# A change to a kernel

A Trainium2 kernel in Tile. Each change is traced through the code before it is run; then its result is given, and at the end why.

## The inputs

From the reference program:

~~~python
D_MODEL = 2048
BATCH = 1
SEQ = 256
DEPTH = 2
HEAD_DIM = 128
GRID_W = 64
BLOCK = 128
EPS = 1e-6
NEG_INF = -1e30
NA_HEADS = 8
NA_WIN_R = 8
NA_WIN_C = 16
GQ_HEADS = 8
GKV_HEADS = 2
ROPE_BASE = 10000.0
DIL_GROUPS = ((128, 1), (512, 4), (2048, 16))
DIL_HEADS_PER_GROUP = 4
DIL_HEADS = 12
ALIBI_MAX_EXP = 8.0
WA = NA_HEADS * HEAD_DIM
WB_Q = GQ_HEADS * HEAD_DIM
WB_KV = GKV_HEADS * HEAD_DIM
WC = DIL_HEADS * HEAD_DIM
WC_OUT = DIL_HEADS_PER_GROUP * HEAD_DIM
SPLIT_SIZES = (WA, WA, WA, WB_Q, WB_KV, WB_KV, WC, WC, WC, WA, WB_Q, WC_OUT, 3 * D_MODEL)
N_IN = WA * 4 + WB_Q * 2 + WB_KV * 2 + WC * 3 + WC_OUT + 3 * D_MODEL
kernel_name = "hybrid_gated_parallel_encoder"
_drawn_inputs = setup_inputs
def setup_inputs(seed: int = 0) -> dict:
    key = jax.random.key(seed)
    ks = jax.random.split(key, 12)
    f32 = jnp.float32
    return {
        "x": jax.random.normal(ks[0], (BATCH, SEQ, D_MODEL), f32),
        "pre_norm_g": 1.0 + 0.02 * jax.random.normal(ks[1], (DEPTH, D_MODEL), f32),
        "w_in": jax.random.normal(ks[2], (DEPTH, D_MODEL, N_IN), f32) * D_MODEL ** -0.5,
        "b_gate": 0.1 * jax.random.normal(ks[3], (DEPTH, 3 * D_MODEL), f32),
        "q_norm_g": 1.0 + 0.02 * jax.random.normal(ks[4], (DEPTH, HEAD_DIM), f32),
        "k_norm_g": 1.0 + 0.02 * jax.random.normal(ks[5], (DEPTH, HEAD_DIM), f32),
        "rpb": 0.1 * jax.random.normal(ks[6], (DEPTH, NA_HEADS, 2 * NA_WIN_R - 1, 2 * NA_WIN_C - 1), f32),
        "w_branch_a": jax.random.normal(ks[7], (DEPTH, WA, D_MODEL), f32) * WA ** -0.5,
        "w_branch_b": jax.random.normal(ks[8], (DEPTH, WB_Q, D_MODEL), f32) * WB_Q ** -0.5,
        "w_branch_c": jax.random.normal(ks[9], (DEPTH, WC_OUT, D_MODEL), f32) * WC_OUT ** -0.5,
        "w_out": jax.random.normal(ks[10], (DEPTH, D_MODEL, D_MODEL), f32) * D_MODEL ** -0.5,
        "post_norm_g": 1.0 + 0.02 * jax.random.normal(ks[11], (DEPTH, D_MODEL), f32),
    }
def setup_inputs(seed=0):
    import zlib
    import numpy as np
    out = dict(_drawn_inputs(seed))
    spreads = {}
    factors = {'q_norm_g': 8.0, 'k_norm_g': 8.0}
    for name, (base, spread) in spreads.items():
        noise = np.random.default_rng([zlib.crc32(name.encode()), seed]).standard_normal(out[name].shape)
        drawn = base * np.exp(spread * noise) if base else spread * noise
        out[name] = __import__('jax').numpy.asarray(drawn.astype(out[name].dtype))
    for name, factor in factors.items():
        out[name] = (out[name] * factor).astype(out[name].dtype)
    return out
~~~

## The kernel

This version passes the check below.

~~~python
from collections import deque
from contextlib import ExitStack
import numpy as np
import concourse.bass as bass
import concourse.tile as tile
from concourse import mybir
from concourse._compat import with_exitstack
F32 = mybir.dt.float32
FR = mybir.dt.float32r
BF16 = mybir.dt.bfloat16
I32 = mybir.dt.int32
AF = mybir.ActivationFunctionType
ALU = mybir.AluOpType
AX = mybir.AxisListType
PSUM = bass.MemoryType.PSUM
DEPTH, SEQ, DM, HD = 2, 256, 2048, 128
P = 128
GRID_W = 64
EPS = 1e-6
SCALE = HD ** -0.5
NEG = -1e30
WARM = 11
N_U = 46
LA_RAW, LA_HI, LA_LO = 6, 3, 2
LAG = 6
class Blk:
    def __init__(self, w, nk, stat, evac, pre=None):
        self.w, self.nk, self.stat, self.evac, self.pre = w, nk, stat, evac, pre
        self.nc = nk // 2
        self.lag = False
        self.far = False
        self.before = {}
        self.after = {}
    def at(self, when, key, f):
        getattr(self, when).setdefault(key, []).append(f)
@with_exitstack
def trunk(ctx, tc, x, xT, wpack, wbr_a, wbr_b, wbr_c, wout, pre_g, qk_g, bgate, post_g, abias,
          ident_d, rope_d, dist_d, x1, out):
    nc = tc.nc
    const = ctx.enter_context(tc.tile_pool(name="const", bufs=1))
    up = ctx.enter_context(tc.tile_pool(name="up", bufs=N_U))
    work = ctx.enter_context(tc.tile_pool(name="work", bufs=2))
    small = ctx.enter_context(tc.tile_pool(name="small", bufs=4))
    mm = ctx.enter_context(tc.tile_pool(name="mm", bufs=4, space=PSUM))
    aux = ctx.enter_context(tc.tile_pool(name="aux", bufs=1, space=PSUM))
    ctx.enter_context(tc.manual_schedule())
    def U(name, shape, dt=F32):
        return up.tile([P] + shape, dt, name=name, tag="u")
    def f32(ap):
        return ap.bitcast(F32)
    def pair(name, shape):
        return U(name + "h", shape, FR), U(name + "l", shape, FR)
    X = {}
    def load_x(l, nb):
        src = x if l == 0 else x1
        t = U("x", [2, 512])
        nc.sync.dma_start(out=t, in_=src[:, :, nb * 512:(nb + 1) * 512].rearrange("t p n -> p t n"))
        X[nb] = t
    gpre = const.tile([P, DEPTH * 16], F32, name="gpre")
    ident = const.tile([P, P], F32, name="ident")
    rope_c = const.tile([P, 2, 2, P], F32, name="rope_c")
    mhalf = const.tile([P, 8], F32, name="mhalf")
    nc.gpsimd.memset(mhalf, -0.5)
    nc.scalar.activation(mhalf[:, 0:1], mhalf[:, 0:1], AF.Copy)
    warm = U("warm", [2, 512], BF16)
    nc.vector.memset(warm, 0.0)
    wps = mm.tile([P, 512], F32, name="acc")
    for _ in range(WARM):
        nc.tensor.matmul(wps, lhsT=warm[:, 0, 0:P], rhs=warm[:, 1], start=True, stop=True)
    evq, light, heavy, active = deque(), deque(), deque(), []
    flow = dict(cool=0, hold=True, slot=0, split=9)
    def later(g):
        light.append((flow["slot"], g))
    def step(g):
        return next(g, "end") != "end"
    def slot():
        n = 2
        flow["slot"] += 1
        while evq and n and not flow["hold"]:
            if not step(evq[0]):
                evq.popleft()
            n -= 1
        for g in list(active):
            if not step(g):
                active.remove(g)
        if light and light[0][0] < flow["slot"]:
            g = light.popleft()[1]
            if step(g):
                active.append(g)
        elif heavy and not flow["cool"]:
            cool, g = heavy.popleft()
            flow["cool"] = cool
            if step(g):
                active.append(g)
        flow["cool"] = max(0, flow["cool"] - 1)
    def rsqrt(v, n):
        y = small.tile([P, n], F32, name="rs_y")
        nc.gpsimd.tensor_tensor(out=y, in0=v, in1=mhalf[:, :n], op=ALU.pow)
        return y
    def split(src, h, lo, scale=1.0):
        nc.scalar.activation(h, src, AF.Copy, scale=scale)
        if isinstance(scale, float) and scale == 1.0:
            nc.vector.tensor_tensor(out=lo, in0=src, in1=f32(h), op=ALU.subtract)
        else:
            nc.vector.scalar_tensor_tensor(lo, src, scale, f32(h), op0=ALU.mult, op1=ALU.subtract)
    def four_T(src):
        tp = aux.tile([P, 4, P], F32, name="tp", bufs=2)
        for j in range(4):
            nc.tensor.transpose(tp[:, j, :], src(j), ident)
        return tp
    def mm3(out_, lhs, rhs, first, last):
        (lh, ll), (rh, rl) = lhs, rhs
        nc.tensor.matmul(out_, lhsT=lh, rhs=rh, start=first, stop=False)
        nc.tensor.matmul(out_, lhsT=lh, rhs=rl, start=False, stop=False)
        nc.tensor.matmul(out_, lhsT=ll, rhs=rh, start=False, stop=last)
    stream = []
    st = dict(raw=0, hi=0, lo=0, done=-1)
    RAW, HI, LO = {}, {}, {}
    def emit_raw(i):
        b, kc = stream[i]
        if kc == 0 and b.pre:
            b.pre()
        t = U("raw", [2, 512])
        src = b.w[kc].rearrange("p (k n) -> p k n", k=2)
        if i < 2:
            for k in range(2):
                nc.sync.dma_start(out=t[:, k], in_=src[:, k])
        else:
            nc.sync.dma_start(out=t, in_=src)
        RAW[i] = t
    def emit_hi(i, ks=(slice(0, 2),)):
        HI[i] = U("wh", [2, 512], FR)
        for k in ks:
            nc.scalar.copy(HI[i][:, k], RAW[i][:, k])
    def emit_lo(i, ks=(slice(0, 2),)):
        LO[i] = U("wl", [2, 512], FR)
        for k in ks:
            nc.vector.tensor_tensor(out=LO[i][:, k], in0=RAW[i][:, k], in1=f32(HI[i][:, k]), op=ALU.subtract)
        del RAW[i]
    def ahead(i):
        n = len(stream)
        b = stream[i][0]
        la, room = (8, 13) if b.far else (0, 6)
        for key, la, room, f in (("raw", max(LA_RAW, la + 3), 99, emit_raw),
                                 ("hi", max(LA_HI, la + 1), room, emit_hi),
                                 ("lo", max(LA_LO, la), room - 1, emit_lo)):
            most = 9 if key == "raw" else flow["split"]
            while most and st[key] < min(i + 1 + la, n, st["done"] + 1 + room):
                f(st[key])
                st[key] += 1
                most -= 1
    def run_half(i, T, ps):
        b, kc = stream[i]
        wh, wl = HI[i], LO[i]
        c = slice(T * P, (T + 1) * P)
        for k in range(2):
            kt = kc * 2 + k
            h, lo, j = b.stat(kt)
            mm3(ps, (h[:, j, c], lo[:, j, c]), (wh[:, k], wl[:, k]), kt == 0, kt == b.nk - 1)
        if T == 1:
            del HI[i], LO[i]
            st["done"] = i
    prev = {}
    def layer(l):
        blocks = []
        HT, YT, MT, SZ = {}, {}, {}, {}
        S = {}
        QT, KT, V = {}, {}, {}
        before = dict(prev)
        def sq_step(nb, T):
            if "ss0" not in S:
                S["ss0"] = small.tile([P, 2, 4], F32, name="ss0", bufs=2)
            junk = work.tile([P, 512], F32, name="junk", bufs=1)
            nc.scalar.activation(junk, X[nb][:, T], AF.Square, accum_out=S["ss0"][:, T, nb:nb + 1])
        def stats():
            v = small.tile([P, 2], F32, name="v0")
            nc.vector.tensor_reduce(out=v, in_=S["ss0"], axis=AX.X, op=ALU.add)
            nc.vector.tensor_scalar(v, v, 1.0 / DM, EPS, op0=ALU.mult, op1=ALU.add)
            y = rsqrt(v, 2)
            r = small.tile([P, 4, 2], F32, name="rsx", bufs=2)
            nc.vector.tensor_copy(r[:, 0], y)
            nc.vector.tensor_scalar(r[:, 1], y, SCALE, None, op0=ALU.mult)
            nc.vector.tensor_scalar(r[:, 2], y, 0.5, None, op0=ALU.mult)
            nc.vector.scalar_tensor_tensor(r[:, 3], y, 1.0 / HD, y, op0=ALU.mult, op1=ALU.mult)
            for i, key in enumerate(("rs", "rss", "rsh", "rs2")):
                S[key] = [r[:, i, T:T + 1] for T in range(2)]
            S["rsh2"] = r[:, 2]
            flow["hold"] = False
        def gain(kt):
            return gpre[:, l * 16 + kt:l * 16 + kt + 1]
        def ht_x(nb, js):
            t = S["xT", nb]
            if nb not in HT:
                HT[nb] = pair("hT", [4, 256])
            for j in js:
                split(t[:, j], HT[nb][0][:, j], HT[nb][1][:, j], scale=gain(nb * 4 + j))
        def ht_psum(nb, T):
            if nb not in HT:
                HT[nb] = pair("hT", [4, 256])
            h, lo = HT[nb]
            tp = four_T(lambda j: X[nb][:, T, j * P:(j + 1) * P])
            c = slice(T * P, (T + 1) * P)
            t = work.tile([P, 4, P], F32, name="s", bufs=2)
            g = gpre[:, l * 16 + nb * 4:l * 16 + nb * 4 + 4]
            for j in range(4):
                nc.scalar.activation(t[:, j], tp[:, j], AF.Copy, scale=g[:, j:j + 1])
            split(t, h[:, :, c], lo[:, :, c])
        def stat_h(kt):
            h, lo = HT[kt // 4]
            return h, lo, kt % 4
        def stat_y(ub):
            def f(kt):
                h, lo = YT[ub[kt // 4]]
                return h, lo, kt % 4
            return f
        def stat_m(kt):
            h, lo = MT[kt // 4]
            return h, lo, kt % 4
        def proj(nb, evac, pre=None):
            b = Blk([wpack[l, nb, kc] for kc in range(8)], 16, stat_h, evac, pre)
            blocks.append(b)
            return b
        def tr_job(dst, tok, T, n=4):
            tp = aux.tile([P, 4, P], F32, name="tp", bufs=2)
            for j in range(n):
                nc.tensor.transpose(tp[:, j, :], tok[:, T, j * P:(j + 1) * P], ident)
            c = slice(T * P, (T + 1) * P)
            if isinstance(dst, tuple):
                split(tp[:, 0:n], dst[0][:, 0:n, c], dst[1][:, 0:n, c])
            else:
                nc.scalar.copy(dst[:, 0:n, c], tp[:, 0:n])
            yield
        def evac_qk(store, key, which, two):
            tok = {}
            def f(T, ps):
                if T == 0:
                    tok[0] = U("tok", [2, 512])
                    store[key] = pair("qk", [4, 256]) if two else U("qkT", [4, 256])
                nc.scalar.activation(tok[0][:, T], ps, AF.Copy, scale=S[which][T])
                later(tr_job(store[key], tok[0], T))
                yield
            return f
        def evac_v(key, two, then=None):
            def f(T, ps):
                if T == 0:
                    V[key] = pair("v", [2, 512]) if two else U("v", [2, 512])
                if two:
                    split(ps, V[key][0][:, T], V[key][1][:, T], scale=S["rs"][T])
                else:
                    nc.scalar.activation(V[key][:, T], ps, AF.Copy, scale=S["rs"][T])
                if then and T == 1:
                    then()
                yield
            return f
        def evac_z(key):
            tok = {}
            def f(T, ps):
                if T == 0:
                    tok[0] = U("tok", [2, 512])
                    SZ[key] = U("z", [4, 256])
                z = tok[0][:, T]
                nc.scalar.activation(z, ps, AF.Tanh, scale=S["rsh"][T])
                nc.vector.scalar_tensor_tensor(z, z, 1.0, ps, op0=ALU.add, op1=ALU.mult)
                later(tr_job(SZ[key], tok[0], T))
                yield
            return f
        def softmax(sc, p, n, w, f=None):
            nm = small.tile([P, n], F32, name="nm")
            nc.vector.tensor_reduce(out=nm, in_=sc, axis=AX.X, op=ALU.max, negate=True)
            if f is not None:
                nc.vector.tensor_tensor(out=nm, in0=nm, in1=f, op=ALU.mult)
            sm = small.tile([P, n], F32, name="sm")
            for i in range(n):
                nc.scalar.activation(p[:, i], sc[:, i], AF.Exp, bias=nm[:, i:i + 1],
                                     scale=1.0 if f is None else f[:, i:i + 1],
                                     accum_out=sm[:, i:i + 1])
            return sm
        def norm(p, sm, n, rsh):
            r = small.tile([P, n], F32, name="rsum")
            nc.vector.reciprocal(r, sm)
            nc.vector.tensor_tensor(out=r, in0=r, in1=rsh, op=ALU.mult)
            for i in range(n):
                nc.vector.tensor_scalar(p[:, i], p[:, i], r[:, i:i + 1], None, op0=ALU.mult)
        def gate(zb, hh, o, last):
            y = SZ[zb][:, hh]
            nc.vector.tensor_tensor(out=y, in0=o, in1=y, op=ALU.mult)
            if last:
                YT[zb] = pair("yT", [4, 256])
                split(SZ[zb], *YT[zb])
        def head_job(zb, hh, q, k, v, bias=None, f=None):
            sc = aux.tile([P, 2, 256], F32, name="sc")
            for T in range(2):
                c = slice(T * P, (T + 1) * P)
                mm3(sc[:, T], (q[0][:, c], q[1][:, c]), k, True, True)
            sp = U("sp", [2, 2, 256])
            s, p = sc, sp[:, 1]
            if bias is not None:
                s = sp[:, 0]
                nc.vector.tensor_tensor(out=s, in0=sc, in1=bias, op=ALU.add)
            sm = softmax(s, p, 2, 256, f=f)
            yield
            norm(p, sm, 2, S["rsh2"])
            yield
            tp = aux.tile([P, 2, 256], F32, name="tp", bufs=2)
            for T in range(2):
                for kk in range(2):
                    nc.tensor.transpose(tp[:, kk, T * P:(T + 1) * P], p[:, T, kk * P:(kk + 1) * P], ident)
            pp = U("pp", [2, 2, 256], FR)
            ph, pl = pp[:, 0], pp[:, 1]
            split(tp, ph, pl)
            yield
            o = aux.tile([P, 256], F32, name="o")
            for kk in range(2):
                mm3(o, v(kk), (ph[:, kk], pl[:, kk]), kk == 0, kk == 1)
            gate(zb, hh, o, hh == 3)
        def cols(pr, *ix):
            return pr[0][ix], pr[1][ix]
        ALL = slice(None)
        def job_a(u, hh, bias):
            q, k, v = QT["a", u], KT["a", u], V["a", u]
            d = slice(hh * P, (hh + 1) * P)
            return head_job(("a", u), hh, cols(q, ALL, hh), cols(k, ALL, hh),
                            lambda kk: cols(v, ALL, kk, d), bias=bias)
        def job_b(u, hh):
            d = slice(u * P, (u + 1) * P)
            return head_job(("b", u), hh, cols(QT["b", u], ALL, hh), cols(KT["b"], ALL, u),
                            lambda kk: cols(V["b"], ALL, kk, d), f=S["bf", u][:, hh])
        def job_c(hh, dist):
            q, k = [QT["c", g] for g in range(3)], [KT["c", g] for g in range(3)]
            v = [V["c", g] for g in range(3)]
            d = slice(hh * P, (hh + 1) * P)
            ps_ = []
            for T in range(2):
                c = slice(T * P, (T + 1) * P)
                sc = aux.tile([P, 1, 512], F32, name="sc")
                mm3(sc[:, 0, 0:256], cols(q[0], ALL, hh, c), cols(k[0], ALL, hh), True, True)
                for g in (1, 2):
                    nc.tensor.matmul(sc[:, 0, 128 + g * 128:256 + g * 128], lhsT=q[g][:, hh, c],
                                     rhs=k[g][:, hh, c], start=True, stop=True)
                sp = U("sp", [2, 1, 512])
                s, p = sp[:, 0], sp[:, 1]
                nc.vector.scalar_tensor_tensor(s[:, 0], dist[:, T], -(2.0 ** (-8.0 * (hh + 1) / 12)),
                                               sc[:, 0], op0=ALU.mult, op1=ALU.add)
                sm = softmax(s, p, 1, 512)
                ps_.append(p)
                yield
                norm(p, sm, 1, S["rsh"][T])
                if T == 0:
                    yield
            yield
            pp = U("pp", [2, 2, 256], FR)
            ph, pl = pp[:, 0], pp[:, 1]
            px = U("px", [2, 256])
            for T in range(2):
                c = slice(T * P, (T + 1) * P)
                tp = four_T(lambda j: ps_[T][:, 0, j * P:(j + 1) * P])
                split(tp[:, 0:2], ph[:, :, c], pl[:, :, c])
                nc.scalar.copy(px[:, :, c], tp[:, 2:4])
                yield
            o = aux.tile([P, 256], F32, name="o")
            for kk in range(2):
                mm3(o, cols(v[0], ALL, kk, d), (ph[:, kk], pl[:, kk]), kk == 0, False)
            for T in range(2):
                c = slice(T * P, (T + 1) * P)
                for g in (1, 2):
                    nc.tensor.matmul(o[:, c], lhsT=v[g][:, T, d], rhs=px[:, g - 1, c],
                                     start=False, stop=T == 1 and g == 2)
            gate(("c", 0), hh, o, hh == 3)
        def a_unit(u):
            bias = {}
            def pre():
                for i in range(2):
                    b = U("abias", [2, 2, 256])
                    nc.sync.dma_start(out=b, in_=abias[l, u, i].rearrange("p (h t k) -> p h t k", h=2, t=2))
                    bias[i] = b
            def go():
                for hh in range(4):
                    heavy.append((2, job_a(u, hh, bias[hh // 2][:, hh % 2])))
            proj(18 + u, evac_z(("a", u)))
            proj(0 + u, evac_qk(QT, ("a", u), "rss", True))
            proj(2 + u, evac_qk(KT, ("a", u), "rs", True))
            proj(4 + u, evac_v(("a", u), True, go), pre=pre)
        def b_tables():
            gq = U("gq", [4, P])
            nc.sync.dma_start(out=gq, in_=bass.AP(tensor=qk_g.tensor, offset=qk_g.offset + l * 4 * P,
                                                  ap=[[0, P], [P, 4], [1, P]]))
            tb = U("ropeg", [4, 2, P])
            for i in range(4):
                nc.gpsimd.tensor_tensor(out=tb[:, i], in0=rope_c[:, i % 2],
                                        in1=gq[:, i:i + 1, :].to_broadcast([P, 2, P]), op=ALU.mult)
            S["rope"] = tb
        def rope(dst, ps, T, n, which):
            tb = S["rope"]
            ct, sn = tb[:, 2 * which, T], tb[:, 2 * which + 1, T]
            nc.vector.tensor_tensor(out=dst.rearrange("p (h d) -> p h d", h=n),
                                    in0=ps.rearrange("p (h d) -> p h d", h=n),
                                    in1=ct[:, None, :].to_broadcast([P, n, P]), op=ALU.mult)
            yield
            tm = work.tile([P, 512], F32, name="s", bufs=2)[:, :n * P]
            v5 = lambda ap: ap.rearrange("p (h a s i) -> p h a s i", h=n, a=2, s=2)
            s4 = sn.rearrange("p (a s i) -> p a s i", a=2, s=2)
            for s in range(2):
                nc.vector.tensor_tensor(out=v5(tm)[:, :, :, s, :], in0=v5(ps)[:, :, :, 1 - s, :],
                                        in1=s4[:, None, :, s, :].to_broadcast([P, n, 2, 32]), op=ALU.mult)
            nc.vector.tensor_tensor(out=dst, in0=dst, in1=tm, op=ALU.add)
            yield
        def head_norm(ps, T, n):
            ss = small.tile([P, n], F32, name="hss")
            for i in range(n):
                junk = work.tile([P, 512], F32, name="junk", bufs=1)
                nc.scalar.activation(junk[:, :P], ps[:, i * P:(i + 1) * P], AF.Square,
                                     accum_out=ss[:, i:i + 1])
            nc.vector.tensor_scalar(ss, ss, S["rs2"][T], EPS, op0=ALU.mult, op1=ALU.add)
            return rsqrt(ss, n)
        def evac_qb(u):
            tok = {}
            def f(T, ps):
                if T == 0:
                    tok[0] = U("tok", [2, 512])
                    S["bf", u] = small.tile([P, 4, 2], F32, name="bf", bufs=2)
                    QT["b", u] = pair("qk", [4, 256])
                y = head_norm(ps, T, 4)
                yield from rope(tok[0][:, T], ps, T, 4, 0)
                nc.vector.tensor_scalar(S["bf", u][:, :, T], y, S["rss"][T], None, op0=ALU.mult)
                later(tr_job(QT["b", u], tok[0], T))
            return f
        def evac_kvb(T, ps):
            if T == 0:
                vb, kb = U("vb", [2, 2, 256], FR), U("kb", [2, 2, 256], FR)
                V["b"] = vb[:, 0], vb[:, 1]
                KT["b"] = kb[:, 0], kb[:, 1]
                S["kb"] = U("tok", [2, 256])
            tok = S["kb"]
            split(ps[:, 256:512], V["b"][0][:, T], V["b"][1][:, T], scale=S["rs"][T])
            y = head_norm(ps, T, 2)
            yield from rope(tok[:, T], ps[:, 0:256], T, 2, 1)
            f = small.tile([P, 2], F32, name="kf")
            nc.vector.tensor_scalar(f, y, S["rs"][T], None, op0=ALU.mult)
            for i in range(2):
                t = tok[:, T, i * P:(i + 1) * P]
                nc.scalar.activation(t, t, AF.Copy, scale=f[:, i:i + 1])
            later(tr_job(KT["b"], tok, T, n=2))
            if T == 1:
                for u in range(2):
                    for hh in range(4):
                        heavy.append((2, job_b(u, hh)))
        def go_c():
            dist = U("dist", [2, 512])
            nc.sync.dma_start(out=dist, in_=dist_d)
            for hh in range(4):
                heavy.append((4, job_c(hh, dist)))
        def merge(nb):
            G, BG = {}, {}
            def pre(i):
                def f():
                    BG[i] = work.tile([P, 512], F32, name="bg", bufs=3)
                    nc.sync.dma_start(out=BG[i], in_=bass.AP(
                        tensor=bgate.tensor, offset=bgate.offset + l * 6144 + i * 2048 + nb * 512,
                        ap=[[0, P], [1, 512]]))
                return f
            def evac_g(i):
                def f(T, ps):
                    if T == 0:
                        G[i] = U("g", [2, 512])
                    g = G[i][:, T]
                    nc.vector.scalar_tensor_tensor(g, ps, S["rs"][T], BG[i], op0=ALU.mult, op1=ALU.add)
                    nc.scalar.activation(g, g, AF.Tanh, scale=0.5)
                    yield
                return f
            def mt_job(T):
                if nb not in MT:
                    MT[nb] = pair("mT", [4, 256])
                h, lo = MT[nb]
                c = slice(T * P, (T + 1) * P)
                tp = four_T(lambda j: G[0][:, T, j * P:(j + 1) * P])
                split(tp, h[:, :, c], lo[:, :, c], scale=0.5)
                yield
            def evac_p(i):
                def f(T, ps):
                    nc.vector.scalar_tensor_tensor(G[i][:, T], G[i][:, T], 1.0, ps, op0=ALU.add, op1=ALU.mult)
                    if i:
                        nc.vector.tensor_tensor(out=G[0][:, T], in0=G[0][:, T], in1=G[i][:, T], op=ALU.add)
                    if i == 1:
                        later(mt_job(T))
                    yield
                return f
            for i in range(3):
                proj(23 + 4 * i + nb, evac_g(i), pre=pre(i))
            for i, w, nk, ub in ((0, wbr_a, 8, (("a", 0), ("a", 1))), (2, wbr_c, 4, (("c", 0),)),
                                 (1, wbr_b, 8, (("b", 0), ("b", 1)))):
                blocks.append(Blk([w[l, nb, kc] for kc in range(nk // 2)], nk, stat_y(ub), evac_p(i)))
        OG, PG, R3 = {}, {}, {}
        def x_new(nb, T):
            nc.vector.scalar_tensor_tensor(X[nb][:, T], OG[nb][:, T], R3[T], X[nb][:, T],
                                           op0=ALU.mult, op1=ALU.add)
            dst = out if l == DEPTH - 1 else x1
            nc.sync.dma_start(out=dst[T, :, nb * 512:(nb + 1) * 512], in_=X[nb][:, T])
        def out_block(nb):
            def pre():
                PG[nb] = work.tile([P, 512], F32, name="bg", bufs=3)
                nc.sync.dma_start(out=PG[nb], in_=bass.AP(
                    tensor=post_g.tensor, offset=post_g.offset + l * DM + nb * 512, ap=[[0, P], [1, 512]]))
                load_x(l, nb)
            def evac(T, ps):
                if nb == 0 and T == 0:
                    S["ss3"] = small.tile([P, 2, 4], F32, name="ss3", bufs=2)
                if T == 0:
                    OG[nb] = U("og", [2, 512])
                junk = work.tile([P, 512], F32, name="junk", bufs=1)
                nc.scalar.activation(junk, ps, AF.Square, accum_out=S["ss3"][:, T, nb:nb + 1])
                nc.vector.tensor_tensor(out=OG[nb][:, T], in0=ps, in1=PG[nb], op=ALU.mult)
                if nb == 3:
                    v = small.tile([P, 1], F32, name="v3")
                    nc.vector.tensor_reduce(out=v, in_=S["ss3"][:, T], axis=AX.X, op=ALU.add)
                    nc.vector.tensor_scalar(v, v, 1.0 / DM, EPS, op0=ALU.mult, op1=ALU.add)
                    R3[T] = rsqrt(v, 1)
                    if l == DEPTH - 1:
                        for k in range(4):
                            x_new(k, T)
                yield
            b = Blk([wout[l, nb, kc] for kc in range(8)], 16, stat_m, evac, pre)
            b.far = nb >= 2
            blocks.append(b)
            return b
        first = proj(22, evac_z(("c", 0)))
        second = None
        for g in range(3):
            b = proj(9 + g, evac_qk(QT, ("c", g), "rss", g == 0))
            second = second or b
        for g in range(3):
            proj(12 + g, evac_qk(KT, ("c", g), "rs", g == 0))
        for g in range(3):
            proj(15 + g, evac_v(("c", g), g == 0, go_c if g == 2 else None))
        a_unit(0)
        a_unit(1)
        proj(20, evac_z(("b", 0)))
        b0 = proj(21, evac_z(("b", 1)))
        b0.at("after", (0, 1), b_tables)
        proj(6, evac_qb(0))
        proj(7, evac_qb(1))
        proj(8, evac_kvb)
        for nb in range(4):
            merge(nb)
        for nb in range(4):
            lastb = out_block(nb)
        lastb.lag = True
        if l == 0:
            S["ht_x"] = ht_x
            for nb in range(1, 4):
                for k in range(2):
                    first.at("after", (2 * nb - 2 + k, 0), lambda nb=nb, k=k: ht_x(nb, (2 * k, 2 * k + 1)))
        else:
            first.lag = first.far = True
            pl = before["last"]
            xn = before["x_new"]
            for blk, key, f, nb, T in (
                    (pl, (2, 1), xn, 0, 0), (pl, (2, 1), xn, 1, 0), (pl, (3, 1), ht_psum, 0, 0),
                    (pl, (4, 1), xn, 2, 0), (pl, (4, 1), ht_psum, 1, 0), (pl, (5, 1), xn, 3, 0),
                    (pl, (5, 1), ht_psum, 2, 0), (pl, (6, 1), ht_psum, 3, 0),
                    (first, (0, 0), xn, 0, 1), (first, (0, 0), xn, 1, 1), (first, (2, 0), ht_psum, 0, 1),
                    (first, (3, 0), xn, 2, 1), (first, (3, 0), ht_psum, 1, 1), (first, (4, 0), xn, 3, 1),
                    (first, (4, 0), ht_psum, 2, 1), (first, (5, 0), ht_psum, 3, 1)):
                blk.at("after", key, lambda f=f, nb=nb, T=T: f(nb, T))
            pl.at("before", (7, 0), lambda: flow.update(split=0))
            first.at("after", (1, 0), lambda: flow.update(split=1))
            first.at("after", (6, 0), lambda: flow.update(split=9))
            first.at("before", (0, 0), lambda: flow.update(hold=True))
        for nb in range(4):
            for T in range(2):
                second.at("after", (1 + nb, T), lambda nb=nb, T=T: sq_step(nb, T))
        second.at("after", (5, 0), stats)
        prev.clear()
        prev["x_new"] = x_new
        prev["last"] = lastb
        return blocks, S
    S0 = None
    for l in range(DEPTH):
        bl, S = layer(l)
        S0 = S0 or S
        for b in bl:
            for kc in range(b.nc):
                stream.append((b, kc))
    nc.sync.dma_start(out=gpre, in_=pre_g)
    for nb in range(4):
        S0["xT", nb] = U("xT", [4, 256])
        t, src = S0["xT", nb], xT[nb].rearrange("p (k n) -> p k n", k=4)
        if nb == 0:
            nc.sync.dma_start(out=t[:, 0:2], in_=src[:, 0:2])
            emit_raw(0)
            nc.sync.dma_start(out=t[:, 2:4], in_=src[:, 2:4])
            emit_raw(1)
        else:
            nc.sync.dma_start(out=t, in_=src)
            emit_raw(2 * nb)
            if nb < 3:
                emit_raw(2 * nb + 1)
    for i in range(7, 11):
        load_x(0, i - 7)
        emit_raw(i)
    st["raw"] = 11
    nc.sync.dma_start(out=ident, in_=ident_d)
    nc.sync.dma_start(out=rope_c, in_=rope_d)
    for i in range(2):
        S0["ht_x"](0, (2 * i, 2 * i + 1))
        emit_hi(i, (0, 1))
        emit_lo(i, (0, 1))
    st["hi"] = st["lo"] = 2
    order = []
    i = 0
    while i < len(stream):
        b = stream[i][0]
        n = b.nc
        if b.lag:
            a = [(i + k, 0) for k in range(n)]
            c = [(i + k, 1) for k in range(n)]
            order += a[:LAG]
            for k in range(n - LAG):
                order += [a[LAG + k], c[k]]
            order += c[n - LAG:]
        else:
            order += [(i + k, T) for k in range(n) for T in range(2)]
        i += n
    ps = {}
    for i, T in order:
        b, kc = stream[i]
        for f in b.before.get((kc, T), ()):
            f()
        if i > 0:
            ahead(i)
        if kc == 0:
            ps[T] = mm.tile([P, 512], F32, name="acc")
        run_half(i, T, ps[T])
        for f in b.after.get((kc, T), ()):
            f()
        if kc == b.nc - 1:
            evq.append(b.evac(T, ps[T]))
        if T == 1 or b.lag:
            slot()
    while evq or active or light:
        slot()
def _tokens():
    T, s, i = np.meshgrid(np.arange(2), np.arange(2), np.arange(64), indexing="ij")
    return (4 * i + 2 * T + s).reshape(2, P)
def _shape_tables():
    tok = _tokens()
    half = HD // 4
    freqs = np.float32(10000.0) ** (-np.arange(half, dtype=np.float32) / np.float32(half))
    rope = np.zeros((P, 2, 2, 2, 2, half), np.float32)
    for a, pos in enumerate((tok // GRID_W, tok % GRID_W)):
        ang = (pos.astype(np.float32)[:, :, None] * freqs).astype(np.float32).transpose(1, 0, 2)
        for s in range(2):
            rope[:, 0, :, a, s] = np.cos(ang)
            rope[:, 1, :, a, s] = np.sin(ang) * (-1.0 if s == 0 else 1.0)
    rope = rope.reshape(P, 2, 2, P)
    dist = np.full((P, 2, 512), 1e31, np.float32)
    allt = tok.reshape(-1)
    for T in range(2):
        tq = tok[T][:, None]
        d = np.abs(tq - allt[None, :])
        dist[:, T, :256] = np.where(d <= 64, d, 1e31)
        for g, dil in ((1, 4), (2, 16)):
            tk = tok[T][None, :]
            d = np.abs(tq - tk) * 2.0 ** (-8.0 * 4 * g / 12)
            ok = (tq % dil == tk % dil) & (np.abs(tq - tk) // dil <= 64)
            dist[:, T, 128 + g * 128:256 + g * 128] = np.where(ok, d, 1e31)
    return rope, dist
def _bias_index():
    tok = _tokens()
    q = tok[:, :, None]
    k = tok.reshape(-1)[None, None, :]
    r, j, kr, c = q // GRID_W, q % GRID_W, k // GRID_W, k % GRID_W
    cs = np.clip(j - 8, 0, GRID_W - 16)
    ok = (c >= cs) & (c < cs + 16)
    idx = (kr - r + 7) * 31 + np.clip(c - j + 15, 0, 30)
    return np.where(ok, idx, 465)
def _pack(w):
    L, K, N = w.shape
    w = w.reshape(L, K // 256, 2, P, N // 512, 512)
    return np.ascontiguousarray(w.transpose(0, 4, 1, 3, 2, 5)).reshape(L, N // 512, K // 256, P, 1024)
def kernel(x, pre_norm_g, w_in, b_gate, q_norm_g, k_norm_g, rpb, w_branch_a, w_branch_b, w_branch_c,
           w_out, post_norm_g):
    import concourse.bacc as bacc
    from concourse.bass_utils import run_bass_kernel_spmd
    A = lambda a: np.asarray(a)
    tok = _tokens()
    flat = tok.reshape(-1)
    rope, dist = _shape_tables()
    swap = np.arange(P).reshape(2, 2, 32)[:, ::-1].reshape(P)
    qg, kg = A(q_norm_g), A(k_norm_g)
    table = np.concatenate([A(rpb).reshape(DEPTH, 8, 465), np.full((DEPTH, 8, 1), NEG, np.float32)], axis=2)
    ab = table[:, :, _bias_index()].reshape(DEPTH, 2, 2, 2, 2, P, 256).transpose(0, 1, 2, 5, 3, 4, 6)
    arrays = {
        "x": A(x)[0][flat].reshape(2, P, DM),
        "xT": A(x)[0][flat].T.reshape(4, 4, P, SEQ).transpose(0, 2, 1, 3).reshape(4, P, 1024),
        "wpack": _pack(A(w_in)),
        "wa": _pack(A(w_branch_a)),
        "wb": _pack(A(w_branch_b)),
        "wc": _pack(A(w_branch_c)),
        "wo": _pack(A(w_out)),
        "pre_g": A(pre_norm_g).reshape(DEPTH * 16, P).T,
        "qk_g": np.stack([qg, qg[:, swap], kg, kg[:, swap]], axis=1),
        "bgate": A(b_gate),
        "post_g": A(post_norm_g),
        "abias": ab.reshape(DEPTH, 2, 2, P, 1024),
        "ident": np.eye(P, dtype=np.float32),
        "rope": rope,
        "dist": dist,
    }
    nc = bacc.Bacc("TRN2", target_bir_lowering=False, num_devices=1)
    feed, args = {}, []
    for name, a in arrays.items():
        a = np.ascontiguousarray(a)
        feed[f"in_{name}_dram"] = a
        args.append(nc.dram_tensor(f"in_{name}_dram", a.shape, mybir.dt.from_np(a.dtype), kind="ExternalInput").ap())
    args.append(nc.dram_tensor("x1_dram", (2, P, DM), F32, kind="Internal").ap())
    args.append(nc.dram_tensor("out_0_dram", (2, P, DM), F32, kind="ExternalOutput").ap())
    with tile.TileContext(nc) as tc:
        trunk(tc, *args)
    r = run_bass_kernel_spmd(nc, [feed], core_ids=[0])
    o = r.results[0]["out_0_dram"].reshape(SEQ, DM)
    res = np.empty((1, SEQ, DM), np.float32)
    res[0, flat] = o
    return res
~~~

## The check

Each version is built for the chip and then run in the instruction-level simulator with its race detector on. The run must end, and the outputs must be finite and agree with the reference within bounds. A version can fail by a data race, a semaphore race, a deadlock, NaN or inf, wrong values, a read of memory that it has not written, or a refusal by the build. The simulator fills memory that was never written with NaN and refuses most reads of bytes that still belong to an earlier tile. Tile gives a tile its slot at its first write; tiles of one tag take their slots in the order in which the code first writes them, while other ready work may be reordered; a deadlock over slots is found when the kernel is built.

## Change 1, to the kernel above

~~~diff
--- before.py
+++ after.py
@@ -69,8 +69,8 @@
         nc.tensor.matmul(wps, lhsT=warm[:, 0, 0:P], rhs=warm[:, 1], start=True, stop=True)
     evq, light, heavy, active = deque(), deque(), deque(), []
     flow = dict(cool=0, hold=True, slot=0, split=9)
-    def later(g):
-        light.append((flow["slot"], g))
+    def later(g, wait=0):
+        light.append((flow["slot"] + wait, g))
     def step(g):
         return next(g, "end") != "end"
     def slot():
@@ -87,7 +87,7 @@
             g = light.popleft()[1]
             if step(g):
                 active.append(g)
-        elif heavy and not flow["cool"]:
+        elif heavy and not light and not flow["cool"]:
             cool, g = heavy.popleft()
             flow["cool"] = cool
             if step(g):
@@ -301,6 +301,7 @@
             yield
             norm(p, sm, 2, S["rsh2"])
             yield
+            yield
             tp = aux.tile([P, 2, 256], F32, name="tp", bufs=2)
             for T in range(2):
                 for kk in range(2):
@@ -439,7 +440,7 @@
             for i in range(2):
                 t = tok[:, T, i * P:(i + 1) * P]
                 nc.scalar.activation(t, t, AF.Copy, scale=f[:, i:i + 1])
-            later(tr_job(KT["b"], tok, T, n=2))
+            later(tr_job(KT["b"], tok, T, n=2), 1)
             if T == 1:
                 for u in range(2):
                     for hh in range(4):
@@ -508,12 +509,17 @@
                     OG[nb] = U("og", [2, 512])
                 junk = work.tile([P, 512], F32, name="junk", bufs=1)
                 nc.scalar.activation(junk, ps, AF.Square, accum_out=S["ss3"][:, T, nb:nb + 1])
+                if nb == 2:
+                    v = small.tile([P, 1], F32, name="v3", bufs=2)
+                    nc.vector.tensor_reduce(out=v, in_=S["ss3"][:, T, 0:3], axis=AX.X, op=ALU.add)
+                    nc.vector.tensor_scalar(v, v, 1.0 / DM, EPS, op0=ALU.mult, op1=ALU.add)
+                    S["v3", T] = v
+                if nb == 3:
+                    v = S["v3", T]
+                    nc.vector.scalar_tensor_tensor(v, S["ss3"][:, T, 3:4], 1.0 / DM, v, op0=ALU.mult, op1=ALU.add)
+                    R3[T] = rsqrt(v, 1)
                 nc.vector.tensor_tensor(out=OG[nb][:, T], in0=ps, in1=PG[nb], op=ALU.mult)
                 if nb == 3:
-                    v = small.tile([P, 1], F32, name="v3")
-                    nc.vector.tensor_reduce(out=v, in_=S["ss3"][:, T], axis=AX.X, op=ALU.add)
-                    nc.vector.tensor_scalar(v, v, 1.0 / DM, EPS, op0=ALU.mult, op1=ALU.add)
-                    R3[T] = rsqrt(v, 1)
                     if l == DEPTH - 1:
                         for k in range(4):
                             x_new(k, T)
~~~

### Trace

1. Hunks in order.
   - `later(g, wait=0)` stores `flow["slot"] + wait` in `light`.
   - The heavy branch of `slot()` also requires `not light`.
   - `head_job` gains a second `yield` between `norm` and the `tp` transposes. This touches `sp`, `pp` (tag u), PSUM `tp` and `o`.
   - `evac_kvb` passes wait 1 for the `KT["b"]` transposes.
   - In `out_block`, tag `v3` goes to bufs=2. A partial sum of `ss3` columns 0:3 is formed at nb 2, and column 3 is added at nb 3. `rsqrt` now comes before the `OG` multiply.

2. `later` default. With wait=0 each entry equals the old one. The queue stays FIFO with non-decreasing keys. The kvb keys are worked out in step 4, and no light entry follows them until `mt_job`.

3. Gate on heavy: can a head job be starved until `stat_y` looks up a missing `YT`? A normal block gives 8 slots. Take slot 0 as the (7,1) slot of a `evac_qk` or `evac_z` block. Slot 0 runs T0's evac and queues key 0. Slot 1 runs T1's evac and pops T0's job. Slot 2 pops T1's job. Heavy is now also barred at slot 0, and is free again from slot 3.
   - c jobs: `go_c` runs at slot 1 after block 9. With cool 4 the starts are 1 and 5, then 9 is barred by the z block's light entries (9 and 10), so 11, then 15. The next block ends at 16. Slot 8 was already barred by `cool` (starts at 5, next allowed 9), so this is the old timetable.
   - a jobs: `go` at slot 1 after a v block gives starts 1, 3, 5, 7. The following z block ends at slot 8, after the last start. Unchanged for both units.
   - b jobs are in step 4.

   No light entry waits on a heavy job, so the gate cannot close for ever.

4. kvb timing. `evac_kvb` takes three steps: up to rope's first yield, up to its second, and the rest. Slot 0: T0 steps 1 and 2. Slot 1: T0 step 3, T1 step 1, key 1+1=2. Slot 2: T1 steps 2 and 3, key 3, and eight b jobs appended. Light pops T0 at slot 3 (2<3) and T1 at slot 4 (3<4). Heavy opens at slot 5, because `not light` holds it until both transposes are emitted. Does a b job read `KT["b"]` too early? `KT["b"]` is written for both halves in slots 3 and 4, and the first read is in slot 5, later in program order. That closes it, and the gate is what covers the delay.

5. Deadline for b. Starts are 5, 7, ..., 19 since gate blocks queue no light. A head job now runs: +0 scores and softmax, +1 norm, +2 nothing, +3 `tp` and `pp`, +4 `o` and `gate`. The last one ends at slot 23. Three g blocks cover slots 1 to 24, `wbr_a` 25 to 28, `wbr_c` 29 and 30. `stat_y` of b is first called before slot 31. `YT["b",1]` is created at 23, so the lookup finds it. The last job of a unit 1 starts at 7 after block 17 and ends at 11, far before `wbr_a`.

6. Extra yield and the single-buffered PSUM tags. Jobs start two slots apart: job k uses `sc` at t, `tp` at t+3, `o` at t+4; job k+1 uses `sc` at t+2, `tp` at t+5, `o` at t+6. Each of `sc`, `tp` and `o` is written and last read inside one step: `softmax` (in an a job the bias add) ends `sc`, `split` ends `tp`, `gate` ends `o`. So no PSUM tile is live across a yield, and bufs=1 is never asked for two. Banks stay 4+2+1+1=8.
   Small tags: `nm` dies at +0 and `sm` at +1. The new yield is after both. `S["bf", u]` is read only at +0 and has no later tile in this layer.

7. Does the longer life of `sp` exceed the 46 u slots and deadlock? Stream tiles during `ahead(i)`: 4 or 5 raw, 3 or 4 high, 2 or 3 low; 12 at the worst moment.
   - At b's first job: HT 8, `YT` c, a0 and a1 6, SZ 2, QT 4, `kb` and `vb` 2, stream 12, together 34. Two `sp` and one `pp` make 37, and G[0] at slot 8 makes 38.
   - At slot 16: HT 8, YT 8, SZ 1, QT 2, K and V 2, stream 12, `sp` 2, `pp` 1, G 2, that is 38.
   - At a0's last jobs (slots 8 to 10 after its v block): HT 8, YT c 2, Q, K and V 6, one `abias`, SZ 1, stream 12, new SZ and tok 2, `sp` 2, `pp` 2 at most, that is 36.
   - The c stage is the heaviest before b: HT 8, Q, K and V 12, SZ 1, dist 1, stream 12, two `sp`, `pp`, `px`, plus next block's tok and SZ, 40. Its jobs have no new yield.
   - The far blocks hold 22 or so stream tiles, layer 0's lagged last block up to 31, with MT 8, X 4 and OG 3 or 4. No head job is alive there.

   All stages with a head job alive stay below 46, with margin for the one-slot extension.

8. `v3`. At nb 2 the columns 0:3 of `S["ss3"][:, T]` are read. Writers are the `accum_out` of `evac` for nb 0, 1 and 2, the last just above in the same call; `evq` is FIFO. Layer 0 makes two tiles (T 0, T 1), both live until nb 3: exactly bufs=2. The layer 1 tiles are written at its own nb 2, long after `rsqrt` read the layer 0 ones. Smaller bufs also reduces SBUF.

9. Arithmetic at nb 3: v = ss·(1/2048) + (sum of three/2048 + EPS). That equals the old value apart from rounding. The in-place `scalar_tensor_tensor` has equal [P,1] shapes for in0, in1 and out, all SBUF fp32 and all starting at partition 0, so the quadrant hazard for two SBUF inputs on VectorE does not arise. The Trainium skill's vector-engine page warns that a DVE write followed at once by a DVE read is not safe without a semaphore. Here the chain reduce, scale, add runs over tiles that Tile tracks, and Tile emits those waits. GpSimd's `pow` reads v and mhalf from SBUF only, so its lack of a PSUM port is not touched.

10. `R3[T]` moved earlier. Is `OG` still ready for `x_new`? In the last layer the loop `x_new(k, T)` remains after the `OG` multiply. In layer 0, T0's evac runs in the slot of (7,0) of the lagged block, followed by (1,1) and then (2,1), where `xn` first reads R3[0]. T1's evac runs in the slot of (7,1), before `hold=True` at first's (0,0), and `xn` for T 1 follows. The tag `rs_y` sees the same sequence of tiles, so R3's lifetime over 4 buffers is unchanged.

11. End loop `while evq or active or light`: heavy is empty since slot 19 of merge 0, so the new condition drops nothing.

12. Weighing. No step found a fault. The riskiest new access is the b jobs' read of `KT["b"]` after its transposes were delayed; `elif heavy and not light and not flow["cool"]` closes it by holding the first job to slot 5. Next is the u-slot pressure, counted at about 40 of 46 while head jobs are alive. The forecast is a pass.

Verdict before the run: it passes the check (chance of passing: 93 in 100).

### Result

The version passed the check.

## Why change 1 passed

A near version read memory that it had not written, or went out of bounds:

~~~text
RuntimeError: Attempt to read data for sbuf tensor kb_4528 (id: 777) accessed memory that's potentially conflicting with
  - wl_4459 (line 48, id: 766)
~~~

From that version to this one:

~~~diff
--- before.py
+++ after.py
@@ -88,5 +88,5 @@
             if step(g):
                 active.append(g)
-        elif heavy and not flow["cool"]:
+        elif heavy and not light and not flow["cool"]:
             cool, g = heavy.popleft()
             flow["cool"] = cool
~~~

The place most likely to break is the first b job's read of `KT["b"]`. `evac_kvb` queues its transposes with wait 1. Count slots from the kvb block's (7,1). T0's transposes get key 1+1=2 and T1's get key 2+1=3, and the eight b jobs enter `heavy` in slot 2. In that slot `light[0][0] < flow["slot"]` is 2 < 2, false, so control falls to the `elif`, with `cool` at 0.

`elif heavy and not light and not flow["cool"]` refuses, because both transposes are still queued. They run in slots 3 and 4, and the first b job in slot 5. `kb` is therefore written before the score matmuls read it.

The near version lacks `not light`. It starts `job_b` in slot 2, and its `mm3` takes `cols(KT["b"], ALL, u)` before any write to `kb`. The message names `kb_4528`, whose bytes potentially conflict with `wl_4459`, an earlier weight tile. It does not name the reader, which is likely that first score matmul.

The rule comes from the code and the stated check: Tile orders conflicting accesses as the program issues them, so a consumer emitted before its producer would read old bytes, and here the simulator refuses that read. The original kernel was safe without the gate: its keys 1 and 2 let the transposes run in slots 2 and 3, which kept the `elif` closed until slot 4.

On a chip. No chip run of this version is shown, and a pass in the simulator leaves that open.

The trace in hindsight. The forecast was right. Step 4 decided it, with keys 2 and 3, transposes in slots 3 and 4 and the first read in slot 5; it named the gate as what covers the delay. It did not say that the ungated branch would fire in slot 2, which the near run shows.

Step 7's "two `sp`" holds for the c stage. c jobs start at least 4 slots apart, the T 0 `sp` is last read at +4 and the T 1 `sp` at +5, and `slot()` steps the active jobs before it starts the next one, so its first `sp` is written after the T 0 `sp` was last read. Step 7 left the next layer's `HT` pairs out of the far-block sum, though `ht_psum` creates them there. The passing build settles that no slot deadlock follows, and the passing run settles the `v3` and `R3` rearrangement in the simulator. No step rested on left-out lines.

To carry over. When a queued producer is given an extra delay, replay the scheduler slot by slot, and check that the branch taken while the producer is not yet ready cannot start its consumer.
